# A change to a kernel

A Trainium2 kernel in raw Bass. Each change is traced through the code before it is run; then its result is given, and at the end why.

## The inputs

From the reference program:

~~~python
D_MODEL = 1024
BATCH = 1
SEQ = 512
DEPTH = 1
N_META = 16
CHUNK = 128
PAD_FRONT = CHUNK - N_META
D_MIX = D_MODEL
RET_HEADS = 4
RET_DK = D_MIX // 2 // RET_HEADS
RET_DV = D_MIX // 2 // RET_HEADS
MLSTM_HEADS = 4
MLSTM_DH = D_MIX // 2 // MLSTM_HEADS
CONV_K = 5
N_EXPERTS = 16
EC_CAPACITY = 2
D_FF = 128 * ((8 * D_MODEL // 3 + 127) // 128)
ROPE_BASE = 10000.0
EPS = 1e-6
NEG = -1e30
RET_QK = RET_HEADS * RET_DK
RET_V = RET_HEADS * RET_DV
ML_W = MLSTM_HEADS * MLSTM_DH
N_GATES = 4 * MLSTM_HEADS
PROJ_SIZES = (RET_QK, RET_QK, RET_V, RET_V, ML_W, ML_W, ML_W, ML_W, N_GATES)
PROJ_COLS = sum(PROJ_SIZES)
SPLIT_AT = tuple(int(s) for s in np.cumsum(PROJ_SIZES)[:-1])
N_MEM = 256
SSD_D_INNER = D_MODEL
SSD_HEAD_DIM = 64
SSD_HEADS = SSD_D_INNER // SSD_HEAD_DIM
SSD_GROUPS = 4
SSD_HEADS_PER_GROUP = SSD_HEADS // SSD_GROUPS
SSD_STATE = 128
SSD_CONV = 4
SSD_CHUNK = 128
SSD_CONV_DIM = SSD_D_INNER + 2 * SSD_GROUPS * SSD_STATE
DIL_HEADS_PER_GROUP = 4
def setup_inputs(seed=0):
    out = dict(first_inputs(seed))
    for name, value in second_inputs(seed + 1).items():
        if name != "x":
            out[name + "_2"] = value
    return out
def setup_inputs(seed=0):
    import zlib
    import numpy as np
    out = dict(_drawn_inputs(seed))
    spreads = {}
    factors = {'conv_b': 3.337,
     'dil_q_norm_w_2': 6.268,
     'dil_k_norm_w_2': 6.015,
     'mem_norm_w_2': 5.351,
     'mem_q_norm_w_2': 7.268,
     'mem_k_norm_w_2': 5.875,
     'ssd_conv_b_2': 8.0,
     'ssd_d_2': 8.0,
     'ssd_norm_w_2': 5.457,
     'norm_ffn_w_2': 3.942}
    for name, (base, spread) in spreads.items():
        noise = np.random.default_rng([zlib.crc32(name.encode()), seed]).standard_normal(out[name].shape)
        drawn = base * np.exp(spread * noise) if base else spread * noise
        out[name] = jnp.asarray(drawn.astype(out[name].dtype))
    for name, factor in factors.items():
        out[name] = (out[name] * factor).astype(out[name].dtype)
    return out
~~~

## The kernel

This version passes the check below. Parts that the changes do not touch are left out, as marked.

~~~python
from contextlib import ExitStack, contextmanager
import concourse.bass as bass
from concourse import mybir
ALU = mybir.AluOpType
ACT = mybir.ActivationFunctionType
F32 = mybir.dt.float32
I32 = mybir.dt.int32
U32 = mybir.dt.uint32
F32R = mybir.dt.float32r
AX_X = mybir.AxisListType.X
P = 128
D = 1024
KD = D // P
SEQ = 512
META = 16
TOK = SEQ + META
# ... lines 17 to 19 left out
NT = SEQ // P
# ... lines 21 to 29 left out
REL_W = REL_BASE + TOK
# ... lines 31 to 41 left out
class Stage:
# ... lines 43 to 49 left out
    def sb(self, name, shape, dt=F32, side="left"):
        return self.stack.enter_context(self.nc.sbuf_tensor(f"{self.name}_{name}", shape, dt, side=side,
                                                            align_bytes=MATMUL_ALIGN if dt == F32R else 32))
    def ps(self, name, shape, dt=F32):
        return self.stack.enter_context(self.nc.psum_tensor(f"{self.name}_{name}", shape, dt))
    def sem(self, name):
        return self.nc.alloc_semaphore(f"{self.name}_{name}")
# ... lines 57 to 61 left out
    before = nc.snapshot_sems()
# ... lines 63 to 66 left out
        self.eng, self.sem, self.n = eng, sem, 0
# ... lines 68 to 75 left out
def load(nc, name, pairs):
    with Stage(nc, name) as st:
        landed = st.sem("landed")
# ... lines 79 to 84 left out
def normalise(nc, name, x, tiles, gain_col, ident, xT, gain_row=None, kept=None, feed=None, prime=False, loads=(), late_loads=(),
# ... lines 86 to 88 left out
    with Stage(nc, name) as st:
# ... lines 90 to 100 left out
        dve_order, loaded, late_in, side_in = (st.sem(s) for s in ("dve_order", "loaded", "late_in", "side_in"))
# ... lines 102 to 268 left out
        self.col, self.rows, self.parts, self.tokens, self.after = col, rows, parts, tokens, after
# ... lines 270 to 284 left out
def project(nc, name, chunks, wide=256, k_max=KD):
# ... lines 286 to 293 left out
    with Stage(nc, name) as st:
        raw = st.sb("raw", [P, 2, k_max, wide])
# ... lines 296 to 370 left out
SIDES = 3
class Feed:
    def __init__(self, nc, st, name, chunks, banks=3, wide=256, k_max=KD, pause=(), lead=0, side=(NT, 256),
# ... lines 374 to 376 left out
        self.first, self.last = {}, {}
# ... lines 378 to 399 left out
        if ring is None:
            ring = (st.sb(name + "_raw", [P, 2, k_max, wide]), st.sb(name + "_high", [P, 2, k_max, wide], F32R),
                    st.sb(name + "_low", [P, 2, k_max, wide], F32R))
        self.raw, self.high, self.low = ring
# ... lines 404 to 445 left out
        kp, nk, cols = self.chunks[c][0].shape
# ... lines 447 to 460 left out
    def sp(self, sp, r=0, rounds=1):
        for t in self.share("sp", r, rounds):
            n = self.job_at.get(t - self.lag - 1, -1)
            if n in self.stores:
                eng, count = self.place[n]
                sp.wait_ge(self.taken[eng], count)
                sp.dma_start(self.jobs[n][1].store, self.staged(n)).then_inc(self.stored[self.stores[n] % 4], 16)
            for c in range(self.loads()):
                if t == (0 if c < 2 else self.split_tick(c - 2)) and c not in self.loaded:
                    if c >= 2:
                        sp.wait_ge(self.low_done, c - 1)
                    owner, at = self.chunk(c)
                    sp.dma_start(owner.slot_of(owner.raw, at), owner.chunks[at][0]).then_inc(owner.raw_in[at % 2], 16)
            for k, c in enumerate(self.sides):
                before = self.last[self.sides[k - SIDES]] if k >= SIDES else None
                if t == (0 if before is None else self.when[before] + self.lag + 1):
                    if before is not None:
                        self.wait_for(sp, before)
                    sp.dma_start(self.side[:, k % SIDES, :, :], self.chunks[c][3]
                                 ).then_inc(self.side_in[k % SIDES], 16)
        if self.at["sp"] == self.ticks and r == rounds - 1 and self.kept is None:
            self.all_stored(sp)
# ... lines 483 to 520 left out
    def take_out(self, engine, which, n):
# ... lines 522 to 525 left out
        if n in self.stores:
# ... lines 527 to 529 left out
            ins = job.emit(self.nc, self.view(n), self.staged(n))
        elif c in self.sides:
            k = self.sides.index(c)
            engine.wait_ge(self.side_in[k % SIDES], 16 * (k // SIDES + 1))
            ins = job.emit(self.nc, self.view(n), self.side[:, k % SIDES, :, :])
        else:
            ins = job.emit(self.nc, self.view(n))
# ... lines 537 to 601 left out
    def load(self, name, pairs, ticks, before=None):
        landed = self.nc.alloc_semaphore(name + "_landed")
# ... lines 604 to 611 left out
def split_of(st, name, shape, side="left"):
# ... lines 613 to 650 left out
def retention(nc, io, rqk, rv, rg, y, feed, rg_last, h_pairs, h_back):
# ... lines 652 to 657 left out
    with Stage(nc, "ret") as st:
# ... lines 659 to 663 left out
        diag = st.sb("diag", [P, REL_W])
        arg = st.sb("arg", [P, REL_W])
# ... lines 666 to 676 left out
        landed, trig_in, rot_half, rotated, abs_done, soft_done, arg_done = (
            st.sem(s) for s in ("landed", "trig_in", "rot_half", "rotated", "abs_done", "soft_done", "arg_done"))
        exp_done, decay_ready, scored, weighted_ready, key_mixed, mix_out = (
            st.sem(s) for s in ("exp_done", "decay_ready", "scored", "weighted_ready", "key_mixed", "mix_out"))
        var_ready, root_ready, dve_order, act_order = (
# ... lines 682 to 871 left out
def mlstm_gates(nc, io, cols, gates16, gates, ident, g_col, exp_col, scratch, feed):
    with Stage(nc, "mlg") as st:
# ... lines 874 to 880 left out
        moved, abs_done, soft_done, rows_done, turn_done, copied, stored, dve_order, act_order = (
# ... lines 882 to 960 left out
def mlstm(nc, io, qk, v1, mo, y, g_col, exp_col, max_dram, feed, mo_last):
# ... lines 962 to 966 left out
    ring = 4
    W = P + 1
    with Stage(nc, "mls") as st:
        raw = st.sb("raw", [P, n_t, TOK])
        arg = st.sb("arg", [P, 3, TOK])
        weight = st.sb("weight", [P, 2, n_t, TOK])
        max_rows = st.sb("max_rows", [P, ring, TOK])
        keep = st.sb("keep", [P, 2, P])
# ... lines 975 to 981 left out
        landed, scored, raw_ready, arg_ready, exp_ready, weight_ready, mix_done, mix_out = (
            st.sem(s) for s in ("landed", "scored", "raw_ready", "arg_ready", "exp_ready", "weight_ready",
                                "mix_done", "mix_out"))
        var_ready, root_ready, gn_in, dve_order = (
# ... lines 986 to 993 left out
        with nc.Block() as block:
# ... lines 995 to 1044 left out
            def _(dve):
# ... lines 1046 to 1048 left out
                def exponents(p, n):
                    h, d = passes[p]
                    i, rows, col = order_of[n]
                    m = p * n_t + n
                    lo, hi = span(d, col, rows)
                    if m >= 3:
                        dve.wait_ge(weight_ready, m - 2)
                    if n == 0:
                        dve.wait_ge(max_in[p // 2 % 2], 32 * (p // 4 + 1))
                    dve.tensor_scalar(arg[:rows, m % 3, lo:hi], max_rows[:rows, p % ring, lo:hi],
                                      g_col[:rows, i, d * HEADS + h:d * HEADS + h + 1], 0.0,
                                      ALU.subtract, ALU.max).then_inc(arg_ready, 1)
# ... lines 1061 to 1168 left out
def turn_rows(nc, name, x, tiles, ident, xT, k_tiles=KD, feed=None):
# ... lines 1170 to 1217 left out
def route(nc, io, h, h_dram, u, u_dram, router_p, ident, slot_gate, slot_tok, ring):
    n_t = len(ALL_TILES)
    with Stage(nc, "route") as st:
# ... lines 1221 to 1228 left out
        small = st.ps("small", [P, 512])
# ... lines 1230 to 1234 left out
        dve_order = st.sem("dve_order")
        with nc.Block() as block:
# ... lines 1237 to 1270 left out
            def _(dve):
                order = InOrder(dve, dve_order)
                dve.tensor_copy(by_expert[:, 0:SEQ], router_p[:EXPERTS, 0:SEQ]).then_inc(taken, 1)
                dve.tensor_copy(by_expert[:, SEQ:SEQ + META], router_p[:EXPERTS, SEQ:SEQ + META]).then_inc(taken, 1)
# ... lines 1275 to 1279 left out
                dve.tensor_tensor(logits[:, :, :], logits[:, :, :],
                                  top1[:, :].unsqueeze(2).broadcast_to([P, n_t, EXPERTS]),
                                  ALU.subtract).then_inc(shifted, 1)
# ... lines 1283 to 1303 left out
            def _(act):
                act.wait_ge(shifted, 1)
                act.activation(logits[:, :, :], logits[:, :, :], ACT.Exp).then_inc(exp_done, 1)
                for q in range(FF_RING):
                    act.wait_ge(ring.raw_in[q], 16)
                    for half in range(2):
                        act.copy(ring.half_of(ring.high, q, half), ring.half_of(ring.raw, q, half)
                                 ).then_inc(ring.high_done, 1)
# ... lines 1312 to 1319 left out
class ExpertRing:
# ... lines 1321 to 1326 left out
        self.raw = st.sb("expert_raw", [P, FF_RING, KD * FF_CHUNK])
# ... lines 1328 to 1347 left out
    def load(self, sp, e, q):
# ... lines 1349 to 1351 left out
        sp.dma_start(self.slot_of(self.raw, q)[:, 0:KD * width], src).then_inc(self.raw_in[q % FF_RING], 16)
# ... lines 1353 to 1359 left out
def expert_ffn(nc, io, u_dram, slot_gate, slot_tok, ident, h_dram, ring):
# ... lines 1361 to 1363 left out
    block_of, half_of, raw, high, low, raw_in, high_done, low_done = (
        ring.block_of, ring.half_of, ring.raw, ring.high, ring.low, ring.raw_in, ring.high_done, ring.low_done)
    with Stage(nc, "ffn") as st:
# ... lines 1367 to 1412 left out
        with nc.Block() as block:
# ... lines 1414 to 1524 left out
            def _(act):
# ... lines 1526 to 1531 left out
                def expert(e, first=False):
                    for q in range(FF_NB):
                        if q >= FF_RING or not first:
                            act.wait_ge(block_used, e * FF_NB + q + 1)
                            act.wait_ge(raw_in[q % FF_RING], (e * per_slot + q // FF_RING) * 16 + 16)
                            for h in range(2):
                                act.copy(half_of(high, q, h), half_of(raw, q, h)).then_inc(high_done, 1)
# ... lines 1539 to 1565 left out
            def _(dve):
# ... lines 1567 to 1574 left out
                def expert(e, first=False):
                    for q in range(FF_NB):
                        for h in range(2 if q >= FF_AHEAD or not first else 0):
                            dve.wait_ge(high_done, (e * FF_NB + q) * 2 + h + 1)
                            ring.make_low(dve, q, h).then_inc(low_done, 1)
# ... lines 1580 to 1597 left out
                def take_x(e, a):
                    dve.wait_ge(x_high_done, 2 * e + a + 1)
                    dve.tensor_tensor(x_part(x_low, a), x_turned_part(), x_part(x_high, a).bitcast(F32),
                                      ALU.subtract).then_inc(x_low_done, 1)
# ... lines 1602 to 1607 left out
def first_block(nc, io, h, h_dram, ident, dbg=None):
# ... lines 1609 to 1613 left out
    with Stage(nc, "b1") as st:
        cols = st.sb("cols", [P, COLS_1_N])
# ... lines 1616 to 1622 left out
        with Stage(nc, "mix") as mx:
# ... lines 1624 to 1641 left out
            def convolved(t):
                def taps(nc):
# ... lines 1644 to 1648 left out
                    for j in range(CONV_K):
                        tap = cols[:, w0 + t * CONV_K + j:w0 + t * CONV_K + j + 1]
                        moved = late["padded"][:, t % 2, j:j + TOK]
                        if j == 0:
                            ins = nc.vector.tensor_scalar(out, moved, tap, cols[:, b0 + t:b0 + t + 1],
                                                          ALU.mult, ALU.add)
                        else:
                            nc.vector.wait_ge(conv_step, (CONV_K - 1) * t + j)
                            ins = nc.vector.scalar_tensor_tensor(out, moved, tap, out, ALU.mult, ALU.add)
                        ins.then_inc(conv_step if j < CONV_K - 1 else conv_done, 1)
# ... lines 1659 to 1752 left out
        with Stage(nc, "moe") as s1:
            ring = ExpertRing(io, s1)
# ... lines 1755 to 1772 left out
SSD_HEADS = 16
SSD_HD = D // SSD_HEADS
SSD_GROUPS = 4
SSD_RATIO = SSD_HEADS // SSD_GROUPS
# ... lines 1777 to 1787 left out
ROT_HALF = ROT // 2
# ... lines 1789 to 1804 left out
def rms_groups(nc, name, xs, groups, width, gain, feed=None):
    n = len(xs)
    with Stage(nc, name) as st:
        squares = st.sb("squares", [P, 2, groups * width])
        ssq = st.sb("ssq", [P, n, groups])
        squared, summed, inverted, rooted, dve_order = (
            st.sem(s) for s in ("squared", "summed", "inverted", "rooted", "dve_order"))
        def grouped(ap):
            return ap.rearrange("p (g w) -> p g w", g=groups)
        with nc.Block() as block:
            @block.scalar
            def _(act):
                for i in range(n):
                    if i >= 2:
                        act.wait_ge(summed, i - 1)
                    act.activation(squares[:, i % 2, :], xs[i], ACT.Square).then_inc(squared, 1)
# ... lines 1821 to 1859 left out
def memory_path(nc, feed, ticks, ident, mem, mem_gain, mem_uT, mkv, mq, y_ssd, ssdS, mqT, mkT, q_gain, k_gain, loads, x_reload):
# ... lines 1861 to 1868 left out
    with Stage(nc, "mpath") as st:
# ... lines 1870 to 1883 left out
        dve_order = st.sem("dve_order")
# ... lines 1885 to 1890 left out
        with nc.Block() as block:
            @block.sync
            def _(sp):
# ... lines 1894 to 1900 left out
                dst, at, landed = x_reload
                sp.dma_start(dst, at).then_inc(landed, 16)
# ... lines 1903 to 1993 left out
            def _(dve):
                order = InOrder(dve, dve_order)
                def ssd_rows(i):
                    dve.wait_ge(ssd_high, i + 1)
                    dve.tensor_tensor(ssdS[1][:, :, cols(i)], turned_of(i, KD), ssdS[0][:, :, cols(i)].bitcast(F32),
                                      ALU.subtract).then_inc(slot_free, 1)
# ... lines 2000 to 2008 left out
                def mem_rows(i):
                    dve.wait_ge(mem_high, i + 1)
                    dve.tensor_tensor(mem_uT[1][:, :, cols(i)], gained[i], mem_uT[0][:, :, cols(i)].bitcast(F32),
                                      ALU.subtract).then_inc(mem_low, 1)
# ... lines 2013 to 2059 left out
                inverted(k_ssq, k_summed, n_mem, k_inverted)
                feed.dve(dve, 16, ticks)
                dve.wait_ge(k_rooted, 1)
                for i in range(n_mem):
                    norm(mkv[:, i, 0:MEM_W], k_ssq[:, i, :], k_gain, k_normed)
                feed.dve(dve, 17, ticks)
                for i in range(n_mem):
                    take_turned(first_k + i, mkT[:, :, cols(i)])
# ... lines 2068 to 2074 stand in the diff
        acum = st.sb("acum", [SSD_HEADS, SEQ])
        ones = st.sb("ones", [SSD_HEADS, SEQ])
        a = st.sb("a", [SSD_HEADS, 1])
        dt_col = st.sb("dt_col", [P, NT, SSD_HEADS])
        small = st.ps("small", [P, NT, 2, SSD_HEADS])
        turned = st.ps("turned", [P, 2, D])
# ... lines 2081 to 2086 stand in the diff
            def _(dve):
                order = InOrder(dve, dve_order)
                order(dve.memset(ones[:, :], 1.0))
                order(dve.tensor_scalar(dt_raw[:, :], dt_raw[:, :], cols[:SSD_HEADS, bias:bias + 1], None, ALU.add))
                dve.scalar_tensor_tensor(soft[:, :], dt_raw[:, :], -1.0, dt_raw[:, :], ALU.mult,
                                         ALU.max).then_inc(abs_done, 1)
                dve.wait_ge(soft_done, 1)
                order(dve.scalar_tensor_tensor(dt[:, :], dt_raw[:, :], 0.0, soft[:, :], ALU.max, ALU.add))
                dve.wait_ge(a_done, 1)
                order(dve.tensor_scalar(soft[:, :], dt[:, :], a[:, :], -1.0, ALU.mult, ALU.mult))
# ... lines 2097 to 2103 stand in the diff
                    dve.wait_ge(x_turned, i + 1)
                    order(dve.tensor_copy(xs[:, i, :], turned[:, i % 2, :]))
                    dve.sem_inc(x_out, 1)
                    order(dve.tensor_tensor(
                        x_dt[:, i, :].rearrange("p (h e) -> p h e", h=SSD_HEADS),
                        xs[:, i, :].rearrange("p (h e) -> p h e", h=SSD_HEADS),
                        dt_col[:, i, :].unsqueeze(2).broadcast_to([P, SSD_HEADS, SSD_HD]), ALU.mult))
                    feed.dve(dve, i, NT)
            @block.scalar
            def _(act):
                order = InOrder(act, act_order)
                act.activation(a[:, :], cols[:SSD_HEADS, a_log:a_log + 1], ACT.Exp).then_inc(a_done, 1)
                act.wait_ge(abs_done, 1)
                order(act.activation(soft[:, :], soft[:, :], ACT.Exp, scale=-1.0))
                act.activation(soft[:, :], soft[:, :], ACT.Ln, bias=1.0).then_inc(soft_done, 1)
# ... lines 2119 to 2123 left out
            def _(pe):
                def turn_x(i):
                    if i >= 2:
                        pe.wait_ge(x_out, i - 1)
                    for k in range(KD):
                        last = pe.transpose(turned[:, i % 2, k * P:(k + 1) * P], xbc[:, k, i * P:(i + 1) * P],
# ... lines 2130 to 2135 left out
                pe.wait_ge(rows_done, 1)
                for i in range(NT):
                    pe.transpose(small[:, i, 0, :], acum[:, i * P:(i + 1) * P], ident[:SSD_HEADS, :SSD_HEADS])
                    last = pe.transpose(small[:, i, 1, :], dt[:, i * P:(i + 1) * P], ident[:SSD_HEADS, :SSD_HEADS])
                last.then_inc(cols_turned, 1)
                feed.pe(pe, 2, 4)
                turn_x(2)
                feed.pe(pe, 3, 4)
# ... lines 2144 to 2186 stand in the diff
            @block.scalar
            def _(act):
                for p in range(SSD_HEADS):
                    g = p // SSD_RATIO
                    if p % SSD_RATIO == 0:
                        if p:
                            act.wait_ge(weight_ready, NT * p)
                        for n in range(NT):
                            act.wait_ge(scored, g * NT + n + 1)
# ... lines 2196 to 2225 stand in the diff
                    dve.scalar_tensor_tensor(y[:, :, part], y[:, :, part], skip[:, p:p + 1],
# ... lines 2227 to 2242 stand in the diff
                    feed.dve(dve, p, SSD_HEADS)
                take_out(SSD_HEADS - 1)
                dve.wait_ge(mix_out, SSD_HEADS)
                feed.wait_for(dve, z_end - 1)
                for i in range(NT):
                    order(dve.tensor_tensor(y[:, i, :], y[:, i, :], z[:, i, :], ALU.mult))
            @block.tensor
            def _(pe):
                def score(g):
                    for n in range(NT):
                        m = g * NT + n
                        if m >= 2:
                            pe.wait_ge(raw_ready, m - 1)
                        pe.matmul(scores[:, m % 2, n * P:], xbc[:, KD + g, n * P:(n + 1) * P],
                                  xbc[:, KD + SSD_GROUPS + g, n * P:SEQ], start=True, stop=True
                                  ).then_inc(scored, 1)
                def mix(p):
                    pe.wait_ge(weight_ready, NT * (p + 1))
                    if p >= 2:
                        pe.wait_ge(mix_out, p - 1)
                    for i in range(NT):
                        for n in range(i + 1):
                            last = pe.matmul(mixed[:, p % 2, i * SSD_HD:(i + 1) * SSD_HD], weight[:, p % 2, n, i * P:(i + 1) * P],
                                             x_dt[:, n, p * SSD_HD:(p + 1) * SSD_HD], start=(n == 0), stop=(n == i))
                        last.then_inc(mix_done, 1)
                score(0)
                for p in range(SSD_HEADS):
                    feed.pe(pe, p, SSD_HEADS)
                    if p % SSD_RATIO == SSD_RATIO - 1 and p + 1 < SSD_HEADS:
                        score(p // SSD_RATIO + 1)
                    mix(p)
def rope(nc, io, qk, feed):
# ... lines 2275 to 2278 left out
    with Stage(nc, "rope") as st:
# ... lines 2280 to 2284 left out
        rest = st.sb("rest", [P, 2, NT, ROT_HALF])
        a, b, c, d = (st.sb(s, [P, heads, ROT_HALF]) for s in "abcd")
        landed, reduced, sines, dve_order = (st.sem(s) for s in ("landed", "reduced", "sines", "dve_order"))
        with nc.Block() as block:
            @block.sync
            def _(sp):
                sp.dma_start(pos_i[:, :], io["positions"]).then_inc(landed, 16)
                sp.dma_start(inv[:, :], io["c_inv"].partition_broadcast(P)).then_inc(landed, 16)
                feed.sp(sp)
                sp.wait_ge(landed, 32)
            @block.vector
            def _(dve):
                order = InOrder(dve, dve_order)
                dve.wait_ge(landed, 32)
# ... lines 2299 to 2326 left out
            def _(act):
                feed.act(act, 0, 4)
                act.wait_ge(reduced, 1)
                act.activation(rest[:, :, :, :], rest[:, :, :, :], ACT.Sin).then_inc(sines, 1)
# ... lines 2331 to 2337 left out
def attend(nc, name, units, ident, groups, wide, scale, s, pT, feed):
    n_u = len(units)
    rounds = n_u + 2
    with Stage(nc, name) as st:
# ... lines 2342 to 2346 left out
        scored, masked, peaked, exped, turn_done, turn_out, mix_done, mix_out, dve_order = (
            st.sem(x) for x in ("scored", "masked", "peaked", "exped", "turn_done", "turn_out", "mix_done",
                                "mix_out", "dve_order"))
        with nc.Block() as block:
            @block.tensor
            def _(pe):
                def score(u):
# ... lines 2354 to 2359 left out
                    last.then_inc(scored, 1)
# ... lines 2361 to 2371 left out
                def mix(u):
                    _, w, _, values, out = units[u]
                    pe.wait_ge(turn_out, (u + 1) * groups)
                    if u:
                        pe.wait_ge(mix_out, u)
# ... lines 2377 to 2380 left out
                    last.then_inc(mix_done, 1)
# ... lines 2382 to 2390 left out
            def _(dve):
                order = InOrder(dve, dve_order)
                for u in range(rounds):
                    if u < n_u:
                        _, w, mask, _, _ = units[u]
                        dve.wait_ge(scored, u + 1)
# ... lines 2397 to 2407 left out
                    if u >= 2:
                        v, out = u - 2, units[u - 2][4]
                        dve.wait_ge(mix_done, v + 1)
                        order(dve.reciprocal(total[:, v % 4:v % 4 + 1], total[:, v % 4:v % 4 + 1]))
                        dve.tensor_scalar(out, mixed[:, 0:out.shape[1]], total[:, v % 4:v % 4 + 1], None,
                                          ALU.mult).then_inc(mix_out, 1)
                    feed.dve(dve, u, rounds)
            @block.scalar
            def _(act):
                for u in range(rounds):
                    if 1 <= u <= n_u:
                        v, w = u - 1, units[u - 1][1]
                        if v >= 2:
                            act.wait_ge(mix_done, v - 1)
# ... lines 2422 to 2425 left out
                    if u < n_u:
                        w = units[u][1]
                        act.wait_ge(peaked, u + 1)
                        if u >= 4:
                            act.wait_ge(mix_out, u - 3)
# ... lines 2431 to 2456 left out
def query_scores(nc, io, x, hn, hnT, ident, v, ix, late, table):
    hc = 2 * PEER_HEADS
    ring = 3
    now = hc - LATE
    w_q = io["peer_w_query_2"][0].rearrange("(k p) c -> p k c", p=P)
    with Stage(nc, "query") as st:
# ... lines 2463 to 2466 left out
        scored, sc_taken = (st.sem(s) for s in ("scored", "sc_taken"))
        dve_order = InOrder(nc.vector, st.sem("best_order"))
        def job(c):
            def emit(nc, ps):
                if c >= ring:
                    nc.scalar.wait_ge(scored, c - ring + 1)
                return nc.scalar.copy(qT[:, c % ring, :], ps)
            def score(nc):
# ... lines 2475 to 2479 left out
                last.then_inc(scored, 1)
            def take(nc):
                nc.scalar.wait_ge(scored, c + 1)
# ... lines 2483 to 2491 left out
        feed = Feed(nc, st, "proj_query", [(w_q[:, :, n * 256:(n + 1) * 256], hnT, [job(2 * n), job(2 * n + 1)])
                                           for n in range(PEER_HEADS)], banks=2, lead=1, dve_first=True)
# ... lines 2494 to 2498 left out
        feed.run(last=table.first_loads)
# ... lines 2500 to 2524 left out
    last = SEL_PIECES - 1
# ... lines 2526 to 2529 left out
    before = {"dot": ("finish", 0), "coef": ("dot", PEER_SLOTS - 1), "acc": ("coef", 0)}
# ... lines 2531 to 2572 left out
        self.raw = st.sb("table_raw", [P, PR_RAW, 2 * D])
# ... lines 2574 to 2580 left out
class Selection:
    def __init__(self, nc, io, st, found, late, match, cand):
# ... lines 2583 to 2598 left out
        self.selected, self.top_ready, self.exp_ready, self.finished = (
            st.sem(x) for x in ("selected", "top_ready", "exp_ready", "finished"))
        self.order = InOrder(self.dve, st.sem("sel_order"))
# ... lines 2602 to 2607 left out
        H, T, order, dve = PEER_HEADS, PEER_TOP, self.order, self.dve
# ... lines 2609 to 2651 left out
    def finish(self, i, turned):
        H, T, order, dve = PEER_HEADS, PEER_TOP, self.order, self.dve
        dve.wait_ge(self.exp_ready, i + 1)
# ... lines 2655 to 2663 left out
def peer_experts(nc, io, hn, hnT, h, ident, found, late, table, a_dram, g_dram, h_dram, out):
# ... lines 2665 to 2675 left out
    with Stage(nc, "peer") as st:
        raw, raw_in = table.raw, table.raw_in
# ... lines 2678 to 2700 left out
        high_done, low_done, scored, summed, gelu_done = (
            st.sem(x) for x in ("high_done", "low_done", "scored", "summed", "gelu_done"))
# ... lines 2703 to 2735 left out
        def used(engine, q):
            if q < PAIRS:
                engine.wait_ge(scored, 2 * (q + 1))
            else:
                engine.wait_ge(summed, q - PAIRS + 1)
        with nc.Block() as block:
            @block.sync
            def _(sp):
                sp.dma_start(select.iota[:, :], io["c_iota128"].partition_broadcast(P)).then_inc(select.iota_in, 16)
# ... lines 2745 to 2831 left out
            def _(pe):
# ... lines 2833 to 2849 left out
                for q in range(PAIRS):
# ... lines 2851 to 2853 left out
                    for j in range(2):
# ... lines 2855 to 2872 left out
                        last.then_inc(scored, 1)
# ... lines 2874 to 2897 left out
            def _(act):
                for q in range(PEER_BLOCKS + 2):
                    if q < PEER_BLOCKS:
# ... lines 2901 to 2903 left out
                        for half in range(2):
                            cols = slice(half * D, (half + 1) * D)
                            act.copy(high[:, q % 2, cols], raw[:, q % PR_RAW, cols]).then_inc(high_done, 1)
                    b = q - 2
                    if 0 <= b < PAIRS:
                        for j in range(2):
                            tile = 2 * b + j
                            act.wait_ge(scored, tile + 1)
# ... lines 2912 to 2915 left out
                    for task in (plan[q - 1] if 1 <= q <= PEER_BLOCKS else ()):
# ... lines 2917 to 2931 left out
                        elif task[0] == "sel" and task[2] == last_piece:
                            i = task[1]
                            act.wait_ge(select.top_ready, i + 1)
                            act.activation(select.top[:, i % 2, :, :], select.top[:, i % 2, :, :], ACT.Exp
                                           ).then_inc(select.exp_ready, 1)
# ... lines 2937 to 2939 left out
                    for task in (plan[q] if q < PAIRS else ()):
                        if task[0] == "g":
# ... lines 2942 to 2953 left out
                            for t in range(G_TOK):
                                col = task[2] * G_TOK + t
                                act.wait_ge(distance, n * G_TOK + t + 1)
                                act.activation(onehot[:, n % AB_RING, 1, t, :], onehot[:, n % AB_RING, 1, t, :],
                                               ACT.Relu, scale=turned[:, i, 3, col:col + 1],
                                               bias=turned[:, i, 2, col:col + 1]).then_inc(gated, 1)
                    b = q - PAIRS
                    if 0 <= b < PAIRS:
                        act.wait_ge(product_done, b + 1)
                        if b == 0:
                            act.wait_ge(scored, 2 * PAIRS)
                        act.copy(c_high[:, b % 2, :, :], a_tile[:, b % 2, :, :]).then_inc(c_high_done, 1)
            @block.vector
            def _(dve):
                accumulated = 0
                for q in range(PEER_BLOCKS):
# ... lines 2970 to 2972 left out
                    if 0 <= b < PAIRS:
                        dve.wait_ge(c_high_done, b + 1)
                        dve.tensor_tensor(c_low[:, b % 2, :, :], a_tile[:, b % 2, :, :],
                                          c_high[:, b % 2, :, :].bitcast(F32), ALU.subtract).then_inc(c_low_done, 1)
# ... lines 2977 to 3026 left out
def final_norms(nc, io, h_dram, x, others, ident, uT, feed):
    with Stage(nc, "fin") as st:
# ... lines 3029 to 3036 left out
        others_in, cleared, dve_order = (st.sem(s) for s in ("others_in", "cleared", "dve_order"))
# ... lines 3038 to 3044 left out
        with nc.Block() as block:
            @block.sync
            def _(sp):
                sp.dma_start(x[:, 0, :], h_dram[META:META + P, :]).then_inc(x_in[0], 16)
                sp.dma_start(gains[:, 0, :], io["final_g_row"].partition_broadcast(P)).then_inc(gain_in[0], 16)
# ... lines 3050 to 3079 left out
            def _(dve):
                order = InOrder(dve, dve_order)
                dve.memset(ssq[:, :, :], 1.0).then_inc(cleared, 1)
                for s in range(NT + 2):
# ... lines 3084 to 3099 left out
                    if s >= 2:
                        dve.wait_ge(high_done, s - 1)
                        dve.tensor_tensor(part(uT[1], s - 2), turned_of(s - 2), part(uT[0], s - 2).bitcast(F32),
                                          ALU.subtract).then_inc(low_done, 1)
# ... lines 3104 to 3118 left out
def second_block(nc, io, x, h_dram, ident, out, dbg=None):
# ... lines 3120 to 3123 left out
    acum_dram = nc.dram_tensor("scratch_acum", [SSD_HEADS, SEQ], F32).ap()
# ... lines 3125 to 3127 left out
    with Stage(nc, "b2") as st:
        cols = st.sb("cols", [P, COLS_2_N])
# ... lines 3130 to 3132 left out
        with Stage(nc, "branches") as br:
            normed = Stage(nc, "normed")
            uT = split_of(normed, "uT", [P, KD, SEQ], side="right")
            ring = (br.sb("proj_raw", [P, 2, KD, 256]), br.sb("proj_high", [P, 2, KD, 256], F32R),
# ... lines 3137 to 3157 left out
            def split_merged(t):
                def take_high(nc):
                    nc.scalar.copy(source["merged"][0][:, t, :], merged[:, t, :]).then_inc(merged_high, 1)
                def take_low(nc):
                    nc.vector.wait_ge(merged_high, t + 1)
                    nc.vector.tensor_tensor(source["merged"][1][:, t, :], merged[:, t, :],
                                            source["merged"][0][:, t, :].bitcast(F32), ALU.subtract
# ... lines 3165 to 3179 left out
            def added(n, i, rows, col):
                cols = slice(n * 256, (n + 1) * 256)
# ... lines 3182 to 3197 left out
            merge_feed = Feed(nc, br, "proj_br", branch(1, "w_dil_br_2", lambda: dilS, True) + [
                (w_kv[:, :, n * 256:(n + 1) * 256], lambda: mem_uT, mkv_jobs(n)) for n in range(2 * MEM_W // 256)] +
                branch(0, "w_ssd_br_2", lambda: ssdS) + branch(2, "w_mem_br_2", lambda: source["mem"], last=True) + [
                (w_o[:, :, n * 256:(n + 1) * 256], whole_merged, [added(n, *t) for t in SEQ_TILES])
                for n in range(D // 256)], pause=[mem_end], side=(2, SEQ), ring=ring, primed=True, offset=1)
            gate_feed.primes(merge_feed)
            qkv_staging = normed.sb("qkv_staging", [P, 4, 256], side="right")
            branch_sems = nc.snapshot_sems()
            with Stage(nc, "ssdbuf") as s1:
                y = x[:, 0:NT, :]
# ... lines 3208 to 3214 stand in the diff
                def convolved(t):
                    def emit(nc, ps):
                        a = acc[:, t % 2, :]
                        if t >= 2:
                            nc.vector.wait_ge(silu_done, t - 1)
                        done = SSD_CONV * t
                        for back in range(SSD_CONV):
                            j = SSD_CONV - 1 - back
                            tap = cols[:, w0 + t * SSD_CONV + j:w0 + t * SSD_CONV + j + 1]
                            if back == 0:
                                ins = nc.vector.tensor_scalar(a, ps, tap, cols[:, b0 + t:b0 + t + 1],
                                                              ALU.mult, ALU.add)
                            else:
                                nc.vector.wait_ge(conv_done, done + back - t)
                                ins = nc.vector.scalar_tensor_tensor(a[:, back:SEQ], ps[:, 0:SEQ - back], tap,
                                                                     a[:, back:SEQ], ALU.mult, ALU.add)
                            if j:
                                ins.then_inc(conv_done, 1)
                        return ins
                    def second(nc):
                        nc.scalar.activation(xbc[:, t, :], acc[:, t % 2, :], ACT.Silu).then_inc(silu_done, 1)
# ... lines 3236 to 3245 left out
                chunks.append((w_cols(OFF_DT, SSD_HEADS), uT, [
                    Job("channel", 0, SSD_HEADS, lambda nc, ps: nc.vector.tensor_copy(dt_raw[:, :], ps), "dve")]))
                chunks += [(w_cols(n * 256, 256), uT, turned_z(n)) for n in range(D // 256)]
                chunks += [(w_cols(OFF_DQ + n * 256, 256), uT, kept_qkv(n)) for n in range(3 * DIL_W // 256)]
                ssd_feed = feed = Feed(nc, s1, "proj_ssd", chunks, lead=1, dve_first=True, ring=ring, kept=qkv_staging)
                feed.primes(gate_feed)
                n_xbc = XBC_TILES + 1
                z_end = n_xbc + NT * (D // 256)
                def store_x(sp):
                    sp.dma_start(x_dram, x[:, 0:NT, :]).then_inc(x_stored, 16)
                feed.allot(1)
                final_norms(nc, io, h_dram, x, [(cols[:, :], io["p_cols_2"])], ident, uT, feed)
                feed.run_to(n_xbc + feed.lag + 1, store_x)
# ... lines 3259 to 3267 stand in the diff
                rms_groups(nc, "ssd_norm", [y[:, i, :] for i in range(NT)], SSD_GROUPS, D // SSD_GROUPS,
                           gain_row[:, :], feed)
                feed.run()
                if dbg: dbg("y_ssd", y[:, :, :])
                y_ssd = y
            mq = br.sb("mq", [P, NT, MEM_W])
            dilS = split_of(br, "dilS", [P, dil_k, SEQ])
            with Stage(nc, "dilbuf") as s1:
                qkv = s1.sb("qkv", [P, NT, 3 * DIL_W])
                y = x[:, NT, :].rearrange("p (i c) -> p i c", i=NT)
                q_gain = s1.sb("q_gain", [P, DIL_HD])
                k_gain = s1.sb("k_gain", [P, DIL_HD])
                mask = s1.sb("mask", [P, len(DIL), SEQ])
                feed = gate_feed
                feed.attach(s1)
                feed.load("load_dil", [(qkv[:, :, :], qkv_dram.rearrange("i p c -> p i c")),
                                       (q_gain[:, :], io["dil_q_row"].partition_broadcast(P)),
                                       (k_gain[:, :], io["dil_k_row"].partition_broadcast(P)),
# ... lines 3286 to 3291 left out
                qkT = s1.sb("qkT", [P, 2 * DIL_W // P, SEQ])
# ... lines 3293 to 3297 left out
                for i in range(NT):
                    w = (i + 1) * P
                    for j in range(DIL_J):
# ... lines 3301 to 3306 left out
                        units.append((pieces, w, mask[:, :, SEQ - w:SEQ],
# ... lines 3308 to 3318 left out
            with own_semaphores(nc), Stage(nc, "merge") as s1:
# ... lines 3320 to 3325 left out
                gated, merged_high, merged_low = (s1.sem(s) for s in ("gated", "merged_high", "merged_low"))
                x_back = s1.sem("x_back")
# ... lines 3328 to 3377 left out
        ident = st.sb("ident", [P, P])
# ... lines 3379 to 3454 left out
    arrays, io = {}, {}
    for name, a in {**constants(), **layouts({k: np.asarray(v) for k, v in inputs.items()})}.items():
        arrays[f"in_{name}"] = np.ascontiguousarray(a)
        io[name] = nc.dram_tensor(f"in_{name}", a.shape, mybir.dt.from_np(a.dtype), kind="ExternalInput").ap()
# ... lines 3459 to 3462 left out
~~~

## The check

Each version is built for the chip and then run in the instruction-level simulator with its race detector on. The run must end, and the outputs must be finite and agree with the reference within bounds. A version can fail by a data race, a semaphore race, a deadlock, NaN or inf, wrong values, a read of memory that it has not written, or a refusal by the build. The simulator fills memory that was never written with NaN and refuses most reads of bytes that still belong to an earlier tile.

## Change 1, to the kernel above

~~~diff
--- before.py
+++ after.py
@@ -2068,7 +2068,7 @@
                     feed.dve(dve, 18 + i, ticks)
                 for t in range(18 + n_mem, ticks):
                     feed.dve(dve, t, ticks)
-def ssd_prepare(nc, io, cols, dt_raw, xbc, ident, acum_col, xs, x_dt, scratch, x_stored, feed):
+def ssd_prepare(nc, io, cols, dt_raw, xbc, ident, less_col, xs, x_dt, scratch, x_stored, feed, keep, skip):
     with Stage(nc, "ssp") as st:
         dt = st.sb("dt", [SSD_HEADS, SEQ])
         soft = st.sb("soft", [SSD_HEADS, SEQ])
@@ -2081,6 +2081,7 @@
         abs_done, soft_done, a_done, rows_done, cols_turned, x_turned, x_out, stored, dve_order, act_order = (
             st.sem(s) for s in ("abs_done", "soft_done", "a_done", "rows_done", "cols_turned", "x_turned", "x_out",
                                 "stored", "dve_order", "act_order"))
+        consts_in = st.sem("consts_in")
         bias, a_log = COLS_2["dt_bias"][0], COLS_2["a_log"][0]
         with nc.Block() as block:
             @block.vector
@@ -2097,7 +2098,7 @@
                 dve.tensor_tensor_scan(acum[:, :], ones[:, :], soft[:, :], 0.0, ALU.mult, ALU.add
                                        ).then_inc(rows_done, 1)
                 dve.wait_ge(cols_turned, 1)
-                order(dve.tensor_copy(acum_col[:, :, :], small[:, :, 0, :]))
+                order(dve.tensor_scalar(less_col[:, :, :], small[:, :, 0, :], -1.0, None, ALU.mult))
                 order(dve.tensor_copy(dt_col[:, :, :], small[:, :, 1, :]))
                 dve.wait_ge(x_stored, 16)
                 for i in range(NT):
@@ -2144,43 +2145,41 @@
                 turn_x(3)
             @block.sync
             def _(sp):
+                sp.dma_start(keep[:, :, :], io["c_keep"]).then_inc(consts_in, 16)
+                sp.dma_start(skip[:, :], io["ssd_d_row"].partition_broadcast(P)).then_inc(consts_in, 16)
                 feed.sp(sp, 0, 2)
                 sp.wait_ge(rows_done, 1)
                 sp.dma_start(scratch, acum[:, :]).then_inc(stored, 16)
                 feed.sp(sp, 1, 2)
                 sp.wait_ge(stored, 16)
-def ssd(nc, io, xbc, acum_dram, acum_col, x_dt, z, y, feed, z_end):
+                sp.wait_ge(consts_in, 32)
+def ssd(nc, io, xbc, acum_dram, less_col, x_dt, z, y, feed, z_end, keep, skip):
     ring = 2 * SSD_RATIO
     with Stage(nc, "ssd") as st:
         raw = st.sb("raw", [P, NT, SEQ])
         arg = st.sb("arg", [P, 3, SEQ])
         weight = st.sb("weight", [P, 2, NT, SEQ])
-        keep = st.sb("keep", [P, 2, P])
-        skip = st.sb("skip", [P, SSD_HEADS])
         scores = st.ps("scores", [P, 2, 512])
         mixed = st.ps("mixed", [P, 2, 512])
-        landed, scored, raw_ready, arg_ready, exp_ready, weight_ready, mix_done, mix_out, dve_order = (
-            st.sem(s) for s in ("landed", "scored", "raw_ready", "arg_ready", "exp_ready", "weight_ready",
-                                "mix_done", "mix_out", "dve_order"))
+        scored, raw_ready, exp_ready, weight_ready, mix_done, mix_out, dve_order = (
+            st.sem(s) for s in ("scored", "raw_ready", "exp_ready", "weight_ready", "mix_done", "mix_out", "dve_order"))
         rows_in = [st.sem("rows_in0"), st.sem("rows_in1")]
         with nc.Block() as block:
             @block.sync
             def _(sp):
                 def rows_of(group):
                     if group >= 2:
-                        sp.wait_ge(arg_ready, NT * SSD_RATIO * (group - 1))
+                        sp.wait_ge(exp_ready, NT * SSD_RATIO * (group - 1))
                     for hd in range(group * SSD_RATIO, (group + 1) * SSD_RATIO):
                         sp.dma_start(xbc[:, hd % ring, :], acum_dram[hd:hd + 1, :].partition_broadcast(P)
                                      ).then_inc(rows_in[group % 2], 16)
                 rows_of(0)
-                sp.dma_start(keep[:, :, :], io["c_keep"]).then_inc(landed, 16)
-                sp.dma_start(skip[:, :], io["ssd_d_row"].partition_broadcast(P)).then_inc(landed, 16)
+                feed.sp(sp, 0, SSD_HEADS)
                 rows_of(1)
-                for p in range(SSD_HEADS):
+                for p in range(1, SSD_HEADS):
                     feed.sp(sp, p, SSD_HEADS)
                     if p in (SSD_RATIO, 2 * SSD_RATIO):
                         rows_of(p // SSD_RATIO + 1)
-                sp.wait_ge(landed, 32)
             @block.gpsimd
             def _(pool):
                 feed.pool(pool)
@@ -2196,30 +2195,23 @@
                             act.copy(raw[:, n, n * P:], scores[:, (g * NT + n) % 2, n * P:]).then_inc(raw_ready, 1)
                     for n in range(NT):
                         m = p * NT + n
-                        act.wait_ge(arg_ready, m + 1)
-                        act.activation(arg[:, m % 3, n * P:], arg[:, m % 3, n * P:], ACT.Exp
-                                       ).then_inc(exp_ready, 1)
+                        if m >= 3:
+                            act.wait_ge(weight_ready, m - 2)
+                        if n == 0 and p % SSD_RATIO == 0:
+                            act.wait_ge(rows_in[g % 2], 16 * SSD_RATIO * (g // 2 + 1))
+                        act.activation(arg[:, m % 3, n * P:], xbc[:, p % ring, n * P:], ACT.Exp,
+                                       bias=less_col[:, n, p:p + 1]).then_inc(exp_ready, 1)
                     feed.act(act, p, SSD_HEADS)
             @block.vector
             def _(dve):
                 order = InOrder(dve, dve_order)
-                dve.wait_ge(landed, 32)
-                def exponents(p, n):
-                    m = p * NT + n
-                    if m >= 3:
-                        dve.wait_ge(weight_ready, m - 2)
-                    if n == 0 and p % SSD_RATIO == 0:
-                        group = p // SSD_RATIO
-                        dve.wait_ge(rows_in[group % 2], 16 * SSD_RATIO * (group // 2 + 1))
-                    dve.tensor_scalar(arg[:, m % 3, n * P:], xbc[:, p % ring, n * P:], acum_col[:, n, p:p + 1], 0.0,
-                                      ALU.subtract, ALU.min).then_inc(arg_ready, 1)
                 def weigh(p, n):
                     m = p * NT + n
                     dve.wait_ge(exp_ready, m + 1)
                     if p >= 2:
                         dve.wait_ge(mix_done, NT * (p - 1))
-                    dve.tensor_tensor(weight[:, p % 2, n, n * P:], arg[:, m % 3, n * P:], raw[:, n, n * P:],
-                                      ALU.mult).then_inc(weight_ready, 1)
+                    dve.scalar_tensor_tensor(weight[:, p % 2, n, n * P:], arg[:, m % 3, n * P:], 1.0,
+                                             raw[:, n, n * P:], ALU.min, ALU.mult).then_inc(weight_ready, 1)
                 def take_out(p):
                     part = slice(p * SSD_HD, (p + 1) * SSD_HD)
                     dve.wait_ge(mix_done, NT * (p + 1))
@@ -2227,16 +2219,12 @@
                                              mixed[:, p % 2, 0:NT * SSD_HD].rearrange("p (i e) -> p i e", i=NT),
                                              ALU.mult, ALU.add).then_inc(mix_out, 1)
                 for p in range(SSD_HEADS):
-                    exponents(p, 0)
-                    exponents(p, 1)
                     if p % SSD_RATIO == 0:
                         dve.wait_ge(raw_ready, NT * (p // SSD_RATIO + 1))
                         for n in range(NT):
                             order(dve.tensor_tensor(raw[:, n, n * P:(n + 1) * P], raw[:, n, n * P:(n + 1) * P],
                                                     keep[:, 0, :], ALU.mult))
                     for n in range(NT):
-                        if n + 2 < NT:
-                            exponents(p, n + 2)
                         weigh(p, n)
                     if p:
                         take_out(p - 1)
@@ -3208,7 +3196,9 @@
                 z = s1.sb("z", [P, NT, D])
                 xbc = s1.sb("xbc", [P, XBC_TILES, SEQ])
                 dt_raw = s1.sb("dt_raw", [SSD_HEADS, SEQ])
-                acum_col = s1.sb("acum_col", [P, NT, SSD_HEADS])
+                less_col = s1.sb("less_col", [P, NT, SSD_HEADS])
+                keep = s1.sb("keep", [P, 2, P])
+                skip = s1.sb("skip", [P, SSD_HEADS])
                 acc = s1.sb("acc", [P, 2, SEQ])
                 conv_done, silu_done, x_stored = s1.sem("conv_done"), s1.sem("silu_done"), s1.sem("x_stored")
                 w0, b0 = COLS_2["conv_w"][0], COLS_2["conv_b"][0]
@@ -3259,9 +3249,10 @@
                 with Stage(nc, "ssdbuf2") as s2:
                     x_dt = s2.sb("x_dt", [P, NT, D])
                     feed.allot(6)
-                    ssd_prepare(nc, io, cols, dt_raw, xbc, ident, acum_col, y, x_dt, acum_dram, x_stored, feed)
+                    ssd_prepare(nc, io, cols, dt_raw, xbc, ident, less_col, y, x_dt, acum_dram, x_stored, feed,
+                                keep, skip)
                     feed.allot(34)
-                    ssd(nc, io, xbc, acum_dram, acum_col, x_dt, z, y, feed, z_end)
+                    ssd(nc, io, xbc, acum_dram, less_col, x_dt, z, y, feed, z_end, keep, skip)
                 gain_row = s1.sb("gain_row", [P, D])
                 feed.load("load_ssd_g", [(gain_row[:, :], io["ssd_g_row"].partition_broadcast(P))], 3)
                 feed.allot(8)
~~~

### Trace

1. The hunks, in order.
- `ssd_prepare` signature: `acum_col` becomes `less_col`; `keep` and `skip` are added.
- New semaphore `consts_in` in stage "ssp".
- The copy `acum_col <- small[:, :, 0, :]` becomes `tensor_scalar(less_col, small[:, :, 0, :], -1.0, None, ALU.mult)`; `small` is in PSUM.
- SP of "ssp" loads `keep` and `skip` on `consts_in` and ends with `wait_ge(consts_in, 32)`. In `ssd`, local `keep`, `skip`, `landed` and `arg_ready` go; `rows_of` waits on `exp_ready`; `feed.sp(sp, 0, ...)` moves ahead of `rows_of(1)`.
- ACT computes `Exp(xbc[:, p % ring, n*P:] + less_col[:, n, p])` into `arg[:, m % 3, n*P:]`, with waits on `weight_ready` and `rows_in`. DVE `exponents` goes; `weigh` becomes `(arg min 1.0) mult raw`.
- The `exponents` calls leave the DVE loop.
- `less_col`, `keep`, `skip` are allocated in "ssdbuf".
- Both call sites pass the new names.

2. Who writes `less_col`, `keep`, `skip` before the first read? `less_col` is written whole ([P, NT, 16]) after `dve.wait_ge(cols_turned, 1)`, under `order(...)`. `keep` and `skip` are covered by two DMAs of 16 and `sp.wait_ge(consts_in, 32)`, the full count. The readers sit in the next block; `acum_col` and `x_dt` crossed that same boundary. The `Stage` exit code is left out. The operands are legal: one fp32 PSUM input on DVE, a [128,1] fp32 bias pointer on ACT, two SBUF inputs both starting at partition 0. `less_col` replaces `acum_col` at 256 bytes; `keep` (1024 bytes) and `skip` (64 bytes) now live longer in "ssdbuf". The total cannot be formed.

3. Is an `arg` slot overwritten before DVE has read it? NT = 4, so m runs 0..63. At m = 3 slot 0 is reused, and ACT waits `weight_ready >= 1`, the completion of `weigh(0,0)`, reader of m = 0. At m = 30 it waits 28, which is reader m = 27, slot 0. At m = 63 it waits 61, reader m = 60. DVE reads after `exp_ready >= m + 1`. Both directions are ordered.

4. Are the `xbc` row slots overwritten while ACT reads them? ring = 8. Groups 0 and 2 use slots 0..3, groups 1 and 3 slots 4..7. `rows_of(2)` waits `exp_ready >= 16`, all exps of p = 0..3; `rows_of(3)` waits 32, p = 4..7. ACT waits `rows_in[0] >= 64` at p = 0, `rows_in[1] >= 64` at p = 4, `rows_in[0] >= 128` at p = 8, `rows_in[1] >= 128` at p = 12. Group 2's increments cannot meet the wait for 64, since they are issued only after `exp_ready >= 16`, which follows that wait. Each value has one set of increments.

5. Removed waits. `dve.wait_ge(landed, 32)` is replaced by step 2's wait. DVE's wait on `rows_in` goes, and DVE no longer reads `xbc`. DVE's `weight_ready >= m - 2` goes: did it also order the mask multiply on `raw` after earlier `weigh` reads? At p = 4 DVE waits `raw_ready >= 8`, and ACT issued those copies after `weight_ready >= 16`, so every read of group 0's `raw` finished first. `weigh` writes `weight[:, p % 2]` after `mix_done >= NT*(p-1)`, unchanged.

6. Is there a cycle? At p = 0 ACT copies four scores (`raw_ready` = 4), then exps 0..2, and exp 3 needs `weigh(0,0)`, which needs `raw_ready >= 4` and `exp_ready >= 1`: both available. At p = 4 ACT needs `scored` from `score(1)`, issued by PE at p = 3 before `mix(3)`. `score(1)` at m = 6 waits `raw_ready >= 5`, needing ACT at p = 4, which needs `weight_ready >= 16`. `weigh(3, n)` needs `mix_done >= 8`, `mix(1)`, issued earlier. SP at p = 4 waits `exp_ready >= 16`, which ACT reaches after `feed.act(act, 2)`, needing at most earlier SP rounds by the printed order. The feed's share logic is left out; no cycle shows in the printed lines.

7. What is the exponent? `acum` is the running sum of `soft = dt * a * -1`, with `dt` a softplus and `a = exp(a_log)`, so `acum` decreases along tokens. `xbc[:, slot, l]` holds `acum[p, l]` on every partition s; `less_col[s, n, p] = -acum[p, n*128 + s]`. The argument is `acum[l] - acum[n*128 + s]`. For l at or after the key token it is at most 0. The view starts at `n * P`, so it includes the diagonal 128 x 128 block, and there l < n*128 + s gives a positive argument: the sum of `dt * a` over up to 127 tokens.

8. The old code clamped first: `ALU.subtract, ALU.min` with 0.0, so the exp input never exceeded 0. The new code clamps after: `Exp` writes into `arg` unclamped. fp32 exp overflows above about 88.7, so a mean `dt * a` above 0.70 per token over 127 tokens overflows. The draws of `a_log` and `dt_bias` are left out. `dt_raw` is a projection of normalised rows plus a bias; with 16 heads and a decay rate `a` that differs per head, a head with `a` near 10 needs a mean `dt` of only 0.07. Overflow in at least one head and one of four diagonal blocks is likely, though the printed lines do not give the magnitudes.

9. What follows an overflow? The Trainium skill, "ScalarE: Activation LUTs", states that out-of-range inputs are handled by saturation and that exp of +Inf is +Inf; it does not give the value for a large finite input. If `arg` holds inf, `weigh` computes `min(inf, 1.0) = 1.0`, then multiplies by `raw`, which the `keep[:, 0, :]` multiply has set to 0 in the masked triangle: 1 x 0 = 0, not NaN. For arguments at most 0, `min(exp(x), 1)` equals `exp(min(x, 0))`. So the outputs would be right, and the inf exists only in `arg`, written by the activation and read by `scalar_tensor_tensor`. Whether the run stops at a non-finite intermediate is not stated in the Trainium skill; the failure list counts inf that turns up on the way.

10. Weighing. The synchronisation closes in steps 3 to 6: slot reuse by `weight_ready >= m - 2`, row reuse by `exp_ready >= 16*(group-1)`. No build refusal or unwritten read shows. The one open fault is the clamp moved behind the exp, which would put inf in `arg` on the diagonal block of a fast-decaying head, independent of schedule. It needs both large enough decay sums and a stop on intermediates; if either is missing the version passes, as the `min` removes the inf. The forecast is inf on the way, somewhat ahead of a pass.

Verdict before the run: it produces NaN or inf (chance of passing: 40 in 100).

### Result

The version produced NaN or inf.

~~~text
NonfiniteError: dt.float32@ssdbuf_xbc_set:[[8192, 128], [1, 512]]_acted has 120 nonfinite elements, 0.18310546875%
~~~

## Trying a fix

Steps 7 to 9 found it: `Exp` runs unclamped. The message's 512-column `xbc` view is n = 0; 120 of 65536 results are nonfinite, before `weigh`'s `min`. The clamp must precede `Exp`; `Relu` of `acum[s] - acum[l]`, then `Exp` with scale -1, keeps it on ACT, so `less_col` holds plain `acum`.

~~~diff
--- before.py
+++ after.py
@@ -2099,5 +2099,5 @@
                                        ).then_inc(rows_done, 1)
                 dve.wait_ge(cols_turned, 1)
-                order(dve.tensor_scalar(less_col[:, :, :], small[:, :, 0, :], -1.0, None, ALU.mult))
+                order(dve.tensor_copy(less_col[:, :, :], small[:, :, 0, :]))
                 order(dve.tensor_copy(dt_col[:, :, :], small[:, :, 1, :]))
                 dve.wait_ge(x_stored, 16)
@@ -2164,4 +2164,5 @@
         scored, raw_ready, exp_ready, weight_ready, mix_done, mix_out, dve_order = (
             st.sem(s) for s in ("scored", "raw_ready", "exp_ready", "weight_ready", "mix_done", "mix_out", "dve_order"))
+        act_order = st.sem("act_order")
         rows_in = [st.sem("rows_in0"), st.sem("rows_in1")]
         with nc.Block() as block:
@@ -2186,4 +2187,5 @@
             @block.scalar
             def _(act):
+                order = InOrder(act, act_order)
                 for p in range(SSD_HEADS):
                     g = p // SSD_RATIO
@@ -2200,6 +2202,8 @@
                         if n == 0 and p % SSD_RATIO == 0:
                             act.wait_ge(rows_in[g % 2], 16 * SSD_RATIO * (g // 2 + 1))
-                        act.activation(arg[:, m % 3, n * P:], xbc[:, p % ring, n * P:], ACT.Exp,
-                                       bias=less_col[:, n, p:p + 1]).then_inc(exp_ready, 1)
+                        order(act.activation(arg[:, m % 3, n * P:], xbc[:, p % ring, n * P:], ACT.Relu,
+                                             bias=less_col[:, n, p:p + 1], scale=-1.0))
+                        act.activation(arg[:, m % 3, n * P:], arg[:, m % 3, n * P:], ACT.Exp, scale=-1.0
+                                       ).then_inc(exp_ready, 1)
                     feed.act(act, p, SSD_HEADS)
             @block.vector
~~~

The `Relu` result is at least 0, so `Exp` with scale -1.0 gives at most 1, the same value as the old clamp. `order` makes `Exp` wait for the `Relu` write, and `exp_ready` then also covers the read of `xbc`. Both passes follow the `weight_ready` wait on the slot. One semaphore is added where the change dropped two. The left-out `InOrder` body and a fault hidden behind the first stop are the remaining risks, both small. Chance of passing: 88 in 100.

The patched version passed the check.

The run confirms that clamping through `Relu` before `Exp` passes the simulator's check; the patched version was not run on a chip. It cures the fault, keeps the subtraction on ACT and puts the clamp there too; in change 1 the clamp was the `ALU.min` of `weigh` on DVE. It gives up the single biased `Exp`: each tile takes a second ACT pass, held by `act_order`. `less_col` now holds plain `acum` despite its name, and `ALU.min` with 1.0 in `weigh` has become redundant.

## Why change 1 failed

The deciding rule comes from the message: the run stops at a non-finite activation result, even where a later `ALU.min` would remove it. Before the change, `ALU.subtract, ALU.min` with 0.0 in `exponents` kept every argument of this exp at or below 0.

On a chip, min(inf, 1.0) times the masked `raw` would likely give right weights (not run). The Trainium skill, "ScalarE: Activation LUTs", says that out-of-range inputs are clamped; what exp's table holds for so large a finite input is not printed here, so harm is unsettled.

The trace in hindsight. Steps 7 and 8 decided it, and they hold: the view starting at `n * P` includes the diagonal block, and `Exp` runs before the clamp. The result settles both doubts of step 10: the decay sums are large enough, and the run stops at a non-finite intermediate. The last clause of step 9 read that into the failure list, which prints only "NaN or inf" and does not say where; the message shows it. Step 8 guessed the magnitudes of `dt * a`, since the draws are left out. Step 9 assumed that `keep[:, 0, :]` is zero in the masked triangle, a constant that is not printed. Steps 2 and 6 rested on the left-out `Stage` exit and feed sharing code; the pass of the patched version, which leaves those waits as they were, shows no fault there.

To carry over. When a clamp is moved from before an exp to after it, find the sign and the largest size of the argument over the whole view, including elements that a mask zeroes later. In a causal decay whose view starts at the diagonal block, as here at `n * P`, these lie in the diagonal block.
